# A change to a kernel

A Trainium2 kernel in raw Bass. Each change is traced through the code before it is run; then its result is given, and at the end why.

## The inputs

From the reference program:

~~~python
D_MODEL = 1024
BATCH = 1
SEQ = 1024
DEPTH = 1
DEC_BATCH = 8
DEC_SEQ = 8
PAST_LEN = 8192
PAGE_SIZE = 128
H_A = 4
DK_A = 128
DV_A = 256
W_A_QK = H_A * DK_A
W_A_V = H_A * DV_A
H_B = 8
DK_B = 128
DV_B = 128
W_B_QK = H_B * DK_B
W_B_V = H_B * DV_B
CONV_W = 4
C_CONV = 2 * W_B_QK + W_B_V
D_FF = 4 * D_MODEL
PLE_DIM = 256
MLSTM_CHUNK = 64
GDN_CHUNK = 64
EPS = 1e-6
F_BIAS_LO = 3.0
F_BIAS_HI = 6.0
IN_SIZES = (W_A_QK, W_A_QK, W_A_V, H_A, H_A, W_A_V, C_CONV, H_B, H_B, W_B_V, D_MODEL, D_MODEL)
N_IN = sum(IN_SIZES)
kernel_name = 'hybrid_mlstm_gdn_decode_step'
_drawn_inputs = setup_inputs
def setup_inputs(seed: int = 0) -> dict:
    key = jax.random.key(seed)
    ks = jax.random.split(key, 32)
    f32 = jnp.float32
    def nrm(k, shape, s):
        return (s * jax.random.normal(k, shape, dtype=f32)).astype(f32)
    dt = jnp.exp(jax.random.uniform(ks[16], (DEPTH, H_B), minval=math.log(1e-3), maxval=math.log(1e-1), dtype=f32))
    return {
        'x_prompt': nrm(ks[0], (BATCH, SEQ, D_MODEL), 1.0),
        'x_sample': nrm(ks[1], (DEC_BATCH, DEC_SEQ, D_MODEL), 1.0),
        'p_prompt': nrm(ks[2], (DEPTH, BATCH, SEQ, PLE_DIM), 1.0),
        'p_sample': nrm(ks[3], (DEPTH, DEC_BATCH, DEC_SEQ, PLE_DIM), 1.0),
        'state_mlstm_C': nrm(ks[4], (DEPTH, DEC_BATCH, H_A, DK_A, DV_A), 0.5),
        'state_mlstm_n': nrm(ks[5], (DEPTH, DEC_BATCH, H_A, DK_A), 0.5),
        'state_mlstm_m': 1.0 + nrm(ks[6], (DEPTH, DEC_BATCH, H_A), 0.5),
        'state_gdn_S': nrm(ks[7], (DEPTH, DEC_BATCH, H_B, DK_B, DV_B), 0.3),
        'state_gdn_conv': nrm(ks[8], (DEPTH, DEC_BATCH, CONV_W - 1, C_CONV), 1.0),
        'g_mix': 1.0 + nrm(ks[9], (DEPTH, D_MODEL), 0.05),
        'w_in': nrm(ks[10], (DEPTH, D_MODEL, N_IN), D_MODEL ** -0.5),
        'b_igate': nrm(ks[11], (DEPTH, H_A), 0.1),
        'b_fgate': jnp.linspace(F_BIAS_LO, F_BIAS_HI, H_A, dtype=f32)[None, :] + nrm(ks[12], (DEPTH, H_A), 0.1),
        'g_norm_a': 1.0 + nrm(ks[13], (DEPTH, W_A_V), 0.05),
        'conv_w': nrm(ks[14], (DEPTH, CONV_W, C_CONV), CONV_W ** -0.5),
        'a_log': jnp.log(jax.random.uniform(ks[15], (DEPTH, H_B), minval=1.0, maxval=16.0, dtype=f32)),
        'dt_bias': dt + jnp.log(-jnp.expm1(-dt)),
        'g_norm_b': 1.0 + nrm(ks[17], (DEPTH, DV_B), 0.05),
        'w_pa': nrm(ks[18], (DEPTH, W_A_V, D_MODEL), W_A_V ** -0.5),
        'w_pb': nrm(ks[19], (DEPTH, W_B_V, D_MODEL), W_B_V ** -0.5),
        'w_out': nrm(ks[20], (DEPTH, D_MODEL, D_MODEL), D_MODEL ** -0.5),
        'g_ffn': 1.0 + nrm(ks[21], (DEPTH, D_MODEL), 0.05),
        'w_up': nrm(ks[22], (DEPTH, D_MODEL, D_FF), D_MODEL ** -0.5),
        'w_down': nrm(ks[23], (DEPTH, D_FF, D_MODEL), D_FF ** -0.5),
        'g_ple': 1.0 + nrm(ks[24], (DEPTH, D_MODEL), 0.05),
        'w_pg': nrm(ks[25], (DEPTH, D_MODEL, D_MODEL), D_MODEL ** -0.5),
        'w_pp': nrm(ks[26], (DEPTH, PLE_DIM, D_MODEL), PLE_DIM ** -0.5),
        'g_final': 1.0 + nrm(ks[27], (D_MODEL,), 0.05),
    }
def setup_inputs(seed=0):
    import zlib
    import numpy as np
    out = dict(_drawn_inputs(seed))
    spreads = {}
    factors = {'g_norm_a': 3.872, 'g_norm_b': 3.759, 'g_ple': 30.338}
    for name, (base, spread) in spreads.items():
        noise = np.random.default_rng([zlib.crc32(name.encode()), seed]).standard_normal(out[name].shape)
        drawn = base * np.exp(spread * noise) if base else spread * noise
        out[name] = __import__('jax').numpy.asarray(drawn.astype(out[name].dtype))
    for name, factor in factors.items():
        out[name] = (out[name] * factor).astype(out[name].dtype)
    return out
~~~

## The kernel

This version passes the check below. Parts that the changes do not touch are left out, as marked.

~~~python
from contextlib import ExitStack
from math import log
import concourse.bass as bass
from concourse import mybir
F32 = mybir.dt.float32
F32R = mybir.dt.float32r
ALU = mybir.AluOpType
ACT = mybir.ActivationFunctionType
AX_X = mybir.AxisListType.X
P = 128
D = 1024
KT = D // P
SEQ = 1024
NB, NS = 8, 8
T = SEQ + NB * NS
L = 128
NC = SEQ // L
NCH = NC + 1
TP = NCH * L
GROUPS = [(0, 384), (384, 384), (768, T - 768)]
NG = len(GROUPS)
H_A, DK, DV_A = 4, 128, 256
H_B, DV_B = 8, 128
# ... lines 24 to 33 left out
O_Q, O_K, O_V = 0, 512, 1024
# ... lines 35 to 38 left out
class Event:
    def __init__(self, sem, per=1):
        self.sem, self.per = sem, per
# ... lines 42 to 46 left out
def wait(eng, ev, turn, n):
    eng.wait_ge(ev.sem, ev.at(turn, n))
class Chain:
    def __init__(self, eng, sem, per=0):
        self.eng, self.sem, self.per, self.turn, self.n = eng, sem, per, 0, 0
    def start(self, turn):
        self.turn, self.n = turn, 0
    def __call__(self, ins):
        self.n += 1
        ins.then_inc(self.sem, 1)
        self.eng.wait_ge(self.sem, self.turn * self.per + self.n)
    def end(self):
        assert self.n == self.per, (self.n, self.per)
class Banks:
    def __init__(self, tensors, slots, sem, name):
        self.tensors, self.slots = tensors, {s: i for i, s in enumerate(slots)}
        nb = len(tensors)
        self.uses = [len(range(b, len(slots), nb)) for b in range(nb)]
        self.full = [sem(f"{name}_full{b}") for b in range(nb)]
        self.took = [sem(f"{name}_taken{b}") for b in range(nb)]
# ... lines 67 to 83 left out
    def filled(self, ins, slot):
        ins.then_inc(self.full[self.slots[slot] % len(self.tensors)], 1)
    def read(self, eng, turn, slot):
        b, n = self._at(turn, slot)
        eng.wait_ge(self.full[b], n + 1)
        return self.tensors[b]
    def taken(self, eng, turn, slot):
        b, n = self._at(turn, slot)
        eng.wait_ge(self.took[b], n + 1)
    def release(self, ins, slot):
        ins.then_inc(self.took[self.slots[slot] % len(self.tensors)], 1)
# ... lines 95 to 103 left out
    return ap.unsqueeze(1).to_broadcast([ap.shape[0], n, ap.shape[1]])
# ... lines 105 to 142 stand in the diff
            for i, (a, b) in enumerate(passes):
# ... lines 144 to 158 left out
def build(nc, x_prompt, x_sample, p_prompt, p_sample, state_C, state_n, state_m, state_S, state_conv, g_mix, w_in,
# ... lines 160 to 172 left out
    def event(name, per=1):
        return Event(sem(name), per)
    def landed(name, per=1):
        return Landed(sem(name), per)
    def scratch(name, shape):
        return nc.dram_tensor(name, shape, F32, kind="Internal").ap()
    def sbuf_in(stack):
        return lambda name, shape, dt=F32: stack.enter_context(nc.sbuf_tensor(name, shape, dt))
# ... lines 181 to 186 left out
    win = w_in[0]
    with ctx:
        ctx.enter_context(nc.allow_non_contiguous_dma(reason="small vectors, loaded once"))
        keep = sbuf_in(ctx)
        psum = [ctx.enter_context(nc.psum_tensor(f"bank{b}", [P, 512], F32)) for b in range(8)]
# ... lines 192 to 211 left out
        with ExitStack() as alias:
# ... lines 213 to 218 stand in the diff
        def prologue():
            with ExitStack() as st:
                sb = sbuf_in(st)
# ... lines 222 to 225 left out
                ssq, rs = sb("ssq", [P, NCH]), sb("rs", [P, NCH])
# ... lines 227 to 244 left out
                def raw_copy(eng, half, c, copy):
                    w = rows(c)
                    eng.wait_ge(s_tr[half], c + 1)
# ... lines 248 to 251 left out
                with nc.Block() as block:
                    @block.sync
                    def _(sp):
# ... lines 255 to 262 left out
                        for o, n, q in GATES:
                            sp.dma_start(gwr[:, :, q:q + n], win[:, o:o + n].rearrange("(k p) n -> p k n", p=P)).then_inc(s_w, 16)
# ... lines 265 to 269 left out
                    def _(pool):
# ... lines 271 to 293 left out
                    def _(pe):
                        def raw(c):
# ... lines 296 to 336 left out
                    def _(act):
# ... lines 338 to 383 left out
                    def _(dve):
# ... lines 385 to 428 left out
        def gates(sb):
# ... lines 430 to 451 left out
            s_y, s_i = sem("gate_y"), sem("gate_i_moved")
# ... lines 453 to 466 left out
            class gate:
# ... lines 468 to 476 left out
                def moves(sp):
                    sp.wait_ge(s_y, NG)
                    sp.dma_start(IR[RF:RF + H_A, :], Y[RI:RI + H_A, :]).then_inc(s_i, 16)
                def stores(sp):
                    sp.wait_ge(s_m, 5)
                    sp.dma_start(m_prompt.rearrange("a b h -> h (a b)"), MLAST[RF:RF + H_A, NC - 1:NC]).then_inc(s_rows, 16)
                    sp.dma_start(m_sample[0].rearrange("b h -> h b"), MLAST[RF:RF + H_A, NC:16]).then_inc(s_rows, 16)
# ... lines 484 to 488 left out
                    sp.dma_start(ROWS_A[:, 0, :], R[3][RF:RF + H_A, :]).then_inc(s_rows, 16)
                    sp.dma_start(ROWS_A[:, 1, :], R[3][RB:RB + H_A, :]).then_inc(s_rows, 16)
                    sp.dma_start(DECS_A, DEC[RF:RF + H_A, :]).then_inc(s_rows, 16)
# ... lines 492 to 513 left out
                def product(pe):
                    for g, (o, w) in enumerate(GROUPS):
                        if g == 2:
                            pe.wait_ge(s_y, 1)
                        for k in range(KT):
                            for i, (x, y) in enumerate(((GWL, hhi), (GWH, hlo), (GWH, hhi))):
# ... lines 520 to 527 stand in the diff
                    for c in range(NCH):
# ... lines 529 to 535 left out
                def softplus(act):
                    act.wait_ge(s_b, 64)
                    act.activation(coef[RA:RA + 32, :], coef[RA:RA + 32, :], ACT.Exp).then_inc(s_coef, 1)
                    act.wait_ge(s_y, NG)
                    act.activation(A[:], Y[:], ACT.Abs).then_inc(s_act, 1)
                    act.wait_ge(s_act, 1)
                    act.activation(A[:], A[:], ACT.Exp, scale=-1.0).then_inc(s_act, 1)
# ... lines 543 to 548 left out
                def cumulated(act):
# ... lines 550 to 552 left out
                    act.activation(R[2][RF:RF + 32, 0:T], M[RF:RF + 32, :], ACT.Exp, scale=-1.0).then_inc(s_exp, 1)
# ... lines 554 to 562 left out
                def columns(act):
                    for c in range(NCH):
                        act.wait_ge(s_t, c + 1)
                        src = psum[6 + c % 2][:, 0:3 * P].rearrange("p (i q r) -> p i q r", i=3, r=32)
                        act.activation(TT[:, c], src[:, :, 1:4, 0:8], ACT.Copy).then_inc(s_tc, 1)
                def preacts(dve):
                    dve.wait_ge(s_b, 64)
                    dve.wait_ge(s_c, 4)
                    for g, (o, w) in enumerate(GROUPS):
                        dve.wait_ge(s_p, g + 1)
                        dve.tensor_scalar(Y[:, o:o + w], psum[6 + g % 2][:, 0:w], bias[:], sign[:], ALU.add, ALU.mult).then_inc(s_y, 1)
                def cumulate(dve):
# ... lines 575 to 578 left out
                    dve.wait_ge(s_y, NG)
# ... lines 580 to 597 left out
                def exponents(dve):
# ... lines 599 to 617 left out
                    for part, lo, hi, n in ((prompt, 0, NC, L), (sample, NC, 16, NS)):
                        dve.tensor_tensor(part(R[1], RF), part(R[0], RF), over_tokens(CD[f, lo:hi], n), ALU.add).then_inc(s_e, 1)
# ... lines 620 to 627 left out
                def tables(dve):
# ... lines 629 to 634 left out
                    for v, i in ((0, 0), (1, 1), (2, 2)):
                        ins = dve.tensor_copy(GTA[:, :, v, :].rearrange("p h c -> p c h"), TT[:, :, i, RF // 32 - 1, 0:H_A])
                    ins.then_inc(s_done, 1)
                    dve.wait_ge(s_done, 1)
            return gate
# ... lines 640 to 646 stand in the diff
                return [("dense", j, g) for g in range(NG)]
            def normed(j):
                return [("n", j, g) for g in range(NG)]
            def thirds(*names):
                return [(n, t) for n in names for t in range(3)]
            def order(nxt):
                slots = thirds("p1") + dense(Q_) + [("rep", 0), ("rep", 1)] + dense(V_)[:2] + normed(Q_) + dense(V_)[2:]
                if nxt:
                    slots += dense(K_)[:1] + thirds("e0") + dense(K_)[1:] + dense(Z_)[:1] + thirds("kt", "p2")
                    slots += dense(Z_)[1:2] + thirds("vt") + dense(Z_)[2:]
                else:
                    slots += dense(Z_)[:1] + thirds("e0") + dense(Z_)[1:] + thirds("kt", "p2", "vt")
                for l in range(LOW, LEVELS):
# ... lines 660 to 666 stand in the diff
            early += [("rep", 0), ("rep", 1)] + dense(K_)[2:] + thirds("e0", "kt", "p2", "vt")
            early += order(True)[order(True).index(("z", LOW, 0)):]
            FB = Banks(psum[0:3], dense(K_), sem, "b_first")
            KB0 = Banks(psum[6:8], normed(K_), sem, "b_first_norm")
            ZB = Banks(psum[3:6] + psum[0:3], early, sem, "b_zero")
            B = Banks(psum[0:6], order(True), sem, "b_main")
            LB = Banks(psum[0:6], order(False), sem, "b_last")
            SB = Banks(psum[6:8], scan, sem, "b_scan")
# ... lines 675 to 678 left out
            def read(eng, h, slot):
                banks, turn = ring(h)
                return banks.read(eng, turn, slot)
            def taken(eng, h, slot):
                banks, turn = ring(h)
                banks.taken(eng, turn, slot)
            def release(ins, h, slot):
# ... lines 686 to 695 stand in the diff
                off = sb("b_off", [P, P])
# ... lines 697 to 699 left out
                with ExitStack() as gst:
                    gate = gates(sbuf_in(gst))
# ... lines 702 to 742 left out
                onorm, oscaled = event("b_o_norms", 2), event("b_o_scaled")
# ... lines 744 to 751 left out
                with nc.Block() as block:
                    @block.sync
                    def _(sp):
                        def slab(h, j, pos, head):
                            WS.load(sp, h, pos, win[:, bass.ds(head * P + OFFS[j], P)])
                        def row(h, i):
                            sp.dma_start((GAM, EG, KB)[i][:], ROWS_B[i, bass.ds(h, 1), :].to_broadcast([P, TP])).then_inc(s_row[i].sem, 16)
# ... lines 759 to 765 left out
                            sp.dma_start(S_sample[0, :, bass.ds(h, 1)].rearrange("b a k v -> k (b a) v"), SS[:]).then_inc(s_st.sem, 16)
# ... lines 767 to 772 stand in the diff
                                wait(sp, dx, h, 3)
                                row(h + 1, 0)
# ... lines 775 to 777 left out
                            else:
                                slab(h, Z_, 3, h)
                            if scan:
# ... lines 781 to 786 stand in the diff
                                wait(sp, qd, h, 1)
                                wait(sp, gl, h, 1)
                                row(h + 1, 1)
                            if scan:
                                store_out(h - 1)
                                wait(sp, s_st, h - 1, 2)
# ... lines 793 to 798 stand in the diff
                        slab(0, Q_, 1, 0)
                        gate.moves(sp)
                        slab(0, V_, 2, 0)
                        slab(0, Z_, 3, 0)
# ... lines 803 to 815 stand in the diff
                        row(1, 1)
                        slab(1, V_, 2, 1)
# ... lines 818 to 826 left out
                    def _(pool):
# ... lines 828 to 833 stand in the diff
                            pool.memset(SM[:, l - LOW, :], 0.0).then_inc(s_mask, 1)
# ... lines 835 to 861 left out
                        def turn(h, scan, nxt):
                            if scan:
                                unit_lower(h)
                                WS.split_lo(pool, h, 3)
                            if nxt:
                                WS.split_lo(pool, h, 4)
                            wait(pool, kn, h, 2)
                            wait(pool, s_row[1], h, 1)
                            if scan:
                                SB.taken(pool, h - 1, ("o", NC))
                            pool.tensor_tensor(QD[:], QN[:], EG[:], ALU.mult).then_inc(qd.sem, 1)
# ... lines 873 to 878 stand in the diff
                        pool.memset(QDM[:], 0.0).then_inc(s_zero, 1)
# ... lines 880 to 885 left out
                    def _(pe):
                        def claim(h, slot, *needs):
                            banks, turn = ring(h)
# ... lines 889 to 903 left out
                        def whole(h, j, g, wh, pos):
                            for _ in group(h, j, g, wh, pos):
                                pass
                        def woven(h, j, g, wh, pos, steps):
                            for _ in group(h, j, g, wh, pos, (3, 6)):
                                next(steps, None)
                            next(steps, None)
# ... lines 911 to 915 left out
                        def scan_steps(h):
# ... lines 917 to 991 left out
                        def turn(h, scan, nxt):
                            steps = scan_steps(h - 1) if scan else iter(())
# ... lines 994 to 1071 left out
                        for t in range(3):
                            taken(pe, 0, ("wk", t))
                        with pe.Fori(1, H_B - 1) as h:
                            turn(h, True, True)
# ... lines 1076 to 1083 stand in the diff
                        def seq(x):
                            return x[:, HALO + SEQ:XP_LEN].rearrange("p (b t) -> p b t", t=SP_LEN)
                        def halo(h, j):
# ... lines 1087 to 1091 left out
                            act.activation(seq(XPB)[:, :, 0:HALO], TAPS[:, TAP[j], 0:24].rearrange("p (b t) -> p b t", t=HALO),
                                           ACT.Copy).then_inc(halos.sem, 1)
                        def copy_out(r, j, g):
                            a, w = GROUPS[g]
                            src = read(act, r, ("dense", j, g))
                            n = min(w, SEQ - a)
                            ins = act.activation(XPB[:, HALO + a:HALO + a + n], src[:, 0:n], ACT.Copy)
                            if n < w:
                                ins = act.activation(seq(XPB)[:, :, HALO:], src[:, n:w].rearrange("p (b t) -> p b t", t=NS), ACT.Copy)
                            release(ins, r, ("dense", j, g))
                        def first_tap(r, h, j):
# ... lines 1103 to 1108 left out
                            act.activation(CV[:, 0:CV_LEN], XPB[:, 0:CV_LEN], ACT.Copy, scale=TAPS[:, TAP[j], 24:25]).then_inc(tap0.sem, 1)
# ... lines 1110 to 1123 left out
                        def exps(r, j):
                            for g in range(NG):
                                taken(act, r, ("n", j, g))
                            act.activation(SQ[:, 0:T], SQ[:, 0:T], ACT.Exp, scale=-0.5, bias=(zero, lnq)[j][:]).then_inc(rn.sem, 1)
# ... lines 1128 to 1131 left out
                        def u_copy(h, c):
                            src = SB.read(act, h, ("u", c))
                            SB.release(act.activation(U[c % 2][:], src[:, 0:P], ACT.Copy), ("u", c))
                        def o_copy(h, c):
                            src = SB.read(act, h, ("o", c))
                            SB.release(act.activation(O[:, c * L:c * L + L], src[:, 0:P], ACT.Copy), ("o", c))
# ... lines 1138 to 1252 left out
                        def first_turn():
# ... lines 1254 to 1297 left out
                            squares(1, K_, KN)
                            levels(0, True)
                        first_turn()
# ... lines 1301 to 1312 stand in the diff
                            dve.tensor_copy(TAPS[:].unsqueeze(2), CT[:, :, bass.ds(h, 1), :]).then_inc(taps.sem, 1)
# ... lines 1314 to 1333 left out
                        def scaled_k(h):
                            wait(dve, kn, h, 1)
                            wait(dve, s_row[2], h, 1)
                            dve.tensor_tensor(KB[:], KN[:], KB[:], ALU.mult).then_inc(kb.sem, 1)
# ... lines 1338 to 1362 left out
                        def out_sums(h):
                            SB.taken(dve, h, ("o", NC))
                            dve.tensor_tensor(SQO[:], O[:], O[:], ALU.mult).then_inc(osum.sem, 1)
                            wait(dve, osum, h, 1)
                            dve.tensor_reduce(ssum[:], chunks(SQO[:]), AX_X, ALU.add).then_inc(osum.sem, 1)
# ... lines 1368 to 1441 left out
                        def split(h, pos, r, j):
                            banks, turn = ring(r)
                            WS.split_hi(dve, h, pos, banks, after=(turn, ("dense", j, NG - 1)))
                        def turn(h, scan, nxt):
# ... lines 1446 to 1464 left out
                            if scan:
                                state(h - 1, 6)
# ... lines 1467 to 1474 stand in the diff
                                conv(h, V_, i)
# ... lines 1476 to 1480 left out
                            last_states(h)
# ... lines 1482 to 1489 stand in the diff
                                for i in range(1, W):
# ... lines 1491 to 1518 left out
                        gate.cumulate(dve)
                        for i in range(1, W):
# ... lines 1521 to 1530 stand in the diff
                        scaled_k(0)
                        split(0, 4, 0, V_)
# ... lines 1533 to 1551 left out
                            turn(h, True, True)
# ... lines 1553 to 1561 stand in the diff
            E1 = DV_A + 1
            K_, Q_, VA_, VB_, OA_, OB_ = range(NJ)
# ... lines 1564 to 1582 stand in the diff
                return banks.read(eng, turn, slot)
            def taken(eng, h, slot):
                banks, turn = ring(h)
                banks.taken(eng, turn, slot)
            def release(ins, h, slot):
# ... lines 1588 to 1595 stand in the diff
                ST = sb("a_st", [P, TP])
                KW = sb("a_kw", [P, TP])
# ... lines 1598 to 1627 left out
                with nc.Block() as block:
                    @block.sync
                    def _(sp):
                        def slab(h, j):
                            e = 8 if j == 1 else 1
                            o = offset(h, j) if e == 1 else h * (P // e) + O_Q // e
                            WS.load(sp, h, j, win.rearrange("k (x e) -> k x e", e=e)[:, bass.ds(o, P // e), :])
                        def row(h, i):
                            src = ROWS_A[bass.ds(h, 1), i]
                            sp.dma_start((ROW, WIN)[i][:], src.to_broadcast([P, TP])).then_inc(s_row[i].sem, 16)
                        def store_out(h):
                            for i, n in enumerate(("ta", "tb")):
# ... lines 1640 to 1647 stand in the diff
                                wait(sp, dx, h, 3)
                                row(h + 1, 0)
                                slab(h + 1, K_)
                                wait(sp, qi, h, 1)
                                row(h + 1, 1)
# ... lines 1653 to 1666 stand in the diff
                        turn(H_A - 1, True, False)
                        store_out(H_A - 1)
                        wait(sp, s_ha, H_A - 1, 2)
# ... lines 1670 to 1689 stand in the diff
                    @block.tensor
                    def _(pe):
                        def claim(h, slot, *needs):
                            banks, turn = ring(h)
# ... lines 1694 to 1708 left out
                        def whole(r, h, j, g):
                            for _ in group(r, h, j, g):
                                pass
                        def woven(r, h, j, g, steps):
                            for _ in group(r, h, j, g, (3, 6)):
                                next(steps, None)
                            next(steps, None)
# ... lines 1716 to 1731 left out
                        def scan_steps(h):
# ... lines 1733 to 1761 left out
                        def outputs(h, t):
                            if t == 0:
                                wait(pe, hsc, h, 1)
                            for n, e in (("ta", 0), ("tb", P)):
                                bank = SB.claim(pe, h, (n, t))
                                for i in range(3):
# ... lines 1768 to 1777 stand in the diff
                                whole(h, h, OA_, g)
# ... lines 1779 to 1782 left out
                            steps = scan_steps(h)
                            for g in range(NG):
                                woven(h, h, OB_, g, steps)
                            if nxt:
                                for g in range(NG):
                                    woven(h, h + 1, K_, g, steps)
                                for g in range(NG):
                                    whole(h, h + 1, Q_, g)
# ... lines 1791 to 1807 stand in the diff
                    @block.scalar
                    def _(act):
                        def copy_out(r, j, g):
                            a, w = GROUPS[g]
                            src = read(act, r, ("dense", j, g))[:, 0:w]
                            if j < OA_:
                                ins = act.activation((K, Q, V0, V1)[j][:, a:a + w], src, ACT.Copy, scale=DK ** -0.5 if j == Q_ else 1.0)
                            else:
                                ins = act.activation(OG[j - OA_][:, a:a + w], src, ACT.Tanh, scale=0.5)
                            release(ins, r, ("dense", j, g))
# ... lines 1818 to 1836 left out
                        def row_norms(h):
                            wait(act, fin, h, NL)
                            act.activation(rr[:], rr[:], ACT.Ln).then_inc(lnr.sem, 1)
                            wait(act, lnr, h, 1)
# ... lines 1841 to 1848 stand in the diff
                                wait(act, s_st, h - 1, 4)
# ... lines 1850 to 1863 left out
                            if nxt:
                                for g in range(NG):
                                    copy_out(h, K_, g)
                                for g in range(2):
                                    copy_out(h, Q_, g)
                            row_norms(h)
                            if nxt:
# ... lines 1871 to 1879 stand in the diff
                        turn(H_A - 1, True, False)
                    @block.vector
                    def _(dve):
# ... lines 1883 to 1904 left out
                        def queries(h):
                            wait(dve, s_row[1], h, 1)
                            dve.tensor_tensor(Q[:], Q[:], WIN[:], ALU.mult).then_inc(qi.sem, 1)
                            wait(dve, qi, h, 1)
                            dve.tensor_copy(QM[:].rearrange("p (b x) -> p b x", x=P + NS)[:, :, 0:NS], sequences(Q)).then_inc(qm.sem, 1)
# ... lines 1910 to 1959 left out
                        def split(h, j, r, last):
# ... lines 1961 to 1974 stand in the diff
                            queries(h)
                            if nxt:
                                split(h + 1, K_, h, OA_)
                            for c in range(NC):
                                state(h, c, later)
                            sample_values(h)
                            if nxt:
                                split(h + 1, Q_, h, OB_)
                            sample_states(h)
                            if nxt:
                                split(h + 1, VA_, h, K_)
# ... lines 1986 to 1994 stand in the diff
                        with dve.Fori(1, H_A - 1) as h:
                            turn(h, True, True)
                        turn(H_A - 1, True, False)
                        for t in range(3):
                            out_gate(H_A - 1, t)
        def tail():
            NBLK, HALF = F_FF // D, KT // 2
            S_A, S_B = 0, KT
# ... lines 2003 to 2008 left out
            B = Banks(psum[0:6], dense, sem, "t_main")
# ... lines 2010 to 2013 left out
            with ExitStack() as st:
                sb = sbuf_in(st)
                WS = Weights(sb, sem, "t_w", per=2)
# ... lines 2017 to 2064 left out
                s_y = landed("t_y_stored", NCH)
                with nc.Block() as block:
                    @block.sync
                    def _(sp):
# ... lines 2069 to 2134 left out
                    def _(pool):
# ... lines 2136 to 2185 left out
                    def _(pe):
# ... lines 2187 to 2193 left out
                        def slab(s, j, hi, lo, kt=KT):
                            for g in range(NG):
                                group(s, j, g, hi, lo, kt)
# ... lines 2197 to 2201 left out
                        def slab_by_tile(s, j, hi, lo, need):
                            WS.ready(pe, s, j)
                            slots = [("dense", j, g) for g in range(NG)]
# ... lines 2205 to 2416 left out
                                B.release(dve.tensor_tensor(x, x, G2[:, a:a + w], ALU.add), ("dense", 0, g))
# ... lines 2418 to 2431 left out
                                B.release(dve.tensor_tensor(x, x, G2[:, a:a + w], ALU.add), ("dense", 1, g))
# ... lines 2433 to 2526 left out
                                B.release(dve.tensor_tensor(V2[:, a:a + w], src[:, 0:w], GR[:, a:a + w], ALU.mult), ("dense", j, g))
# ... lines 2528 to 2594 left out
~~~

## The check

Each version is built for the chip and then run in the instruction-level simulator with its race detector on. The run must end, and the outputs must be finite and agree with the reference within bounds. A version can fail by a data race, a semaphore race, a deadlock, NaN or inf, wrong values, a read of memory that it has not written, or a refusal by the build. The simulator fills memory that was never written with NaN and refuses most reads of bytes that still belong to an earlier tile. The race detector takes semaphore waits and drains, with what follows from them, as order. Queue order serves between TensorE's matmuls and transposes, except in the row-tile case below; on another engine it does not order a compute instruction's write after an earlier compute instruction's read, whatever the distance. It also counts as data races, when nothing orders them, two engines on one PSUM bank and 32-partition quadrant, reads included; two matmuls from different row tiles of one tiling mode into one bank and quadrant; and two Pool instructions in which different Q7 cores both read or both write the same 16 partitions, the cores being counted from each operand's start partition. A wait on an engine's compute instruction covers its earlier compute instructions. Most reads of SBUF or PSUM bytes last written under another tensor's name are refused, padding included.

## Change 1, to the kernel above

~~~diff
--- before.py
+++ after.py
@@ -105,38 +105,44 @@
 def slab_of(w, m, first=0, step=1):
     return w.rearrange("k (m s n) -> k m s n", s=step, n=P)[:, bass.ds(m, 1), first, :]
 class Weights:
-    def __init__(self, sb, sem, name, per, raw_slots=1):
-        self.per = per
+    def __init__(self, sb, sem, name, per, raw_slots=1, skip=0, split=None):
+        self.per, self.skip = per, skip
         self.rs = raw_slots
         self.raw = [sb(f"{name}_raw{s}", [P, KT, P], F32) for s in range(raw_slots)]
-        self.hi = [sb(f"{name}_hi{s}", [P, KT, P], F32R) for s in range(2)]
-        self.lo = [sb(f"{name}_lo{s}", [P, KT, P], F32R) for s in range(2)]
+        if split is None:
+            split = [[sb(f"{name}_{n}{s}", [P, KT, P], F32R) for s in range(2)] for n in ("hi", "lo")]
+        self.hi, self.lo = split
         self.landed = [sem(f"{name}_landed{s}") for s in range(raw_slots)]
         self.hi_done, self.lo_done = sem(f"{name}_hi_done"), sem(f"{name}_lo_done")
+    def count(self, h, j):
+        return h * self.per + j - self.skip
     def load(self, eng, h, j, src, kt=KT):
-        n = h * self.per + j
+        n = self.count(h, j)
         if not (isinstance(n, int) and n < self.rs):
             eng.wait_ge(self.lo_done, n - self.rs + 1)
         pattern = "(k p) a n -> p k (a n)" if len(src.shape) == 3 else "(k p) n -> p k n"
         eng.dma_start(self.raw[j % self.rs][:, 0:kt, :], src.rearrange(pattern, p=P)).then_inc(
             self.landed[j % self.rs], 16)
     def split_hi(self, dve, h, j, banks, kt=KT, after=None):
-        n = h * self.per + j
-        dve.wait_ge(self.landed[j % self.rs], (h * (self.per // self.rs) + j // self.rs + 1) * 16)
+        n = self.count(h, j)
+        dve.wait_ge(self.landed[j % self.rs], (h * (self.per // self.rs) + (j - self.skip) // self.rs + 1) * 16)
         if after is not None:
-            banks.read(dve, *after)
+            if after:
+                banks.read(dve, *after)
         elif j >= 2:
             banks.read(dve, h, ("dense", j - 2, NG - 1))
         elif not (isinstance(n, int) and n < 2):
             banks.read(dve, h - 1, ("dense", j - 2 + self.per, NG - 1))
         dve.tensor_copy(self.hi[j % 2][:, 0:kt, :], self.raw[j % self.rs][:, 0:kt, :]).then_inc(self.hi_done, 1)
     def split_lo(self, pool, h, j, kt=KT):
-        n = h * self.per + j
+        n = self.count(h, j)
         pool.wait_ge(self.hi_done, n + 1)
         pool.tensor_tensor(self.lo[j % 2][:, 0:kt, :], self.raw[j % self.rs][:, 0:kt, :],
                            self.hi[j % 2][:, 0:kt, :], ALU.subtract).then_inc(self.lo_done, 1)
     def ready(self, pe, h, j):
-        pe.wait_ge(self.lo_done, h * self.per + j + 1)
+        n = self.count(h, j) + 1
+        if not isinstance(n, int) or n > 0:
+            pe.wait_ge(self.lo_done, n)
     def product(self, pe, j, out, hi, lo, kt=KT, start=True, stop=True, first=0):
         passes = [(self.lo[j % 2], hi), (self.hi[j % 2], lo), (self.hi[j % 2], hi)]
         for k in range(first, kt):
@@ -213,6 +219,11 @@
             gwbuf = sbuf_in(alias)
             GWH = gwbuf("gw_hi", [P, KT, P], F32R)
             GWL = gwbuf("gw_lo", [P, KT, P], F32R)
+        CARRIED = 3 * TP + 4 * KT * P
+        with ExitStack() as alias:
+            cbuf = sbuf_in(alias)
+            CK, CQ, CV0 = (cbuf(n, [P, TP]) for n in ("c_k", "c_q", "c_v0"))
+            CW = [[cbuf(f"c_{n}{s}", [P, KT, P], F32R) for s in range(2)] for n in ("hi", "lo")]
         RI, RF, RA, RB = 0, 32, 64, 96
         GATES = ((O_I, H_A, RI), (O_F, H_A, RF), (O_A, H_B, RA), (O_BETA, H_B, RB))
         ROOTS = [[(P, slice(0, 3))], [(P, slice(3, 6))], [(P, slice(6, NC)), (NB * NS, slice(NC, NCH))]]
@@ -520,8 +531,8 @@
                                 ins = pe.matmul(psum[6 + g % 2][:, 0:w], x[:, k, :], y[:, k, o:o + w],
                                                 start=(k == 0 and i == 0), stop=(k == KT - 1 and i == 2))
                         ins.then_inc(s_p, 1)
-                def taken(pe):
-                    pe.wait_ge(s_y, NG)
+                def taken(eng):
+                    eng.wait_ge(s_y, NG)
                 def turned(pe):
                     pe.wait_ge(s_exp, 9)
                     pe.wait_ge(s_e, 8)
@@ -640,7 +651,8 @@
         def delta():
             OFFS = (O_QKV + H_B * DK, O_QKV, O_QKV + 2 * H_B * DK, O_Z)
             TAP = (1, 0, 2)
-            K_, Q_, V_, Z_ = range(4)
+            K_, Q_, V_, Z_, AK_, AQ_, AV_ = range(7)
+            NEXT = {AK_: (H_B - 1, 4), AQ_: (H_B, 1), AV_: (H_B, 2)}
             S8, NB8 = 8, P // 8
             LOW = 3
             def dense(j):
@@ -660,7 +672,7 @@
                     slots += [("z", l, t) for t in range(3)] + [("e", l, t) for t in range(3)]
                     slots += [("d", l, t) for t in range(3)] if l < LEVELS - 1 else []
                     slots += normed(K_) if nxt and l == LOW else []
-                return slots + thirds("wk")
+                return slots + thirds("wk") + ([] if nxt else dense(AK_) + dense(AQ_) + dense(AV_))
             scan = [(n, c) for c in range(NCH) for n in (("u", "s", "o") if c < NC else ("u", "o", "s0", "s1"))] + \
                    [("turn", t) for t in range(3)]
             early = dense(Q_) + dense(V_) + dense(Z_)[:2] + normed(Q_) + thirds("p1") + dense(Z_)[2:] + dense(K_)[:2]
@@ -686,10 +698,11 @@
                 ring(h)[0].release(ins, slot)
             with ExitStack() as st:
                 sb = sbuf_in(st)
+                sb("b_carried", [P, CARRIED])
+                KN, QN, VS = CK, CQ, CV0
+                WS = Weights(sb, sem, "b_w", per=4, split=CW)
                 XPB = sb("b_xp", [P, XP_LEN])
                 CV = sb("b_cv", [P, XP_LEN])
-                WS = Weights(sb, sem, "b_w", per=4)
-                KN, QN, VS = (sb(n, [P, TP]) for n in ("b_k", "b_q", "b_v"))
                 TAPS = sb("b_taps", [P, 3, 28])
                 HG = sb("b_hg", [P, 4, NCH])
                 SM = sb("b_sm", [P, LEVELS - LOW, P])
@@ -767,6 +780,9 @@
                         def store_out(h):
                             SB.taken(sp, h, ("turn", 2))
                             sp.dma_start(HB[bass.ds(h, 1)].rearrange("a p t -> p (a t)"), HBT[:, 0:T]).then_inc(s_hb.sem, 16)
+                        def ahead(j):
+                            o = {AK_: O_K, AQ_: O_Q, AV_: O_V}[j]
+                            WS.load(sp, *NEXT[j], win[:, o:o + P])
                         def turn(h, scan, nxt):
                             if nxt:
                                 slab(h, K_, 3, h + 1)
@@ -781,6 +797,8 @@
                                 store_state(h - 1)
                             if nxt:
                                 slab(h + 1, Q_, 1, h + 1)
+                            else:
+                                ahead(AK_)
                             if scan:
                                 store_samples(h - 1)
                             if nxt:
@@ -793,6 +811,10 @@
                                 samples(h)
                             if nxt:
                                 slab(h + 1, V_, 2, h + 1)
+                            else:
+                                ahead(AQ_)
+                                ahead(AV_)
+                                WS.load(sp, H_B, 3, win[:, O_V + P:O_V + 2 * P])
                         slab(0, K_, 0, 0)
                         gate.loads(sp)
                         sp.dma_start(gb[:], g_norm_b.rearrange("a n -> n a")).then_inc(s_gb, 16)
@@ -803,13 +825,13 @@
                         gate.stores(sp)
                         for i in (0, 2, 1):
                             row(0, i)
+                        slab(0, K_, 4, 1)
                         sp.wait_ge(gate.done, 1)
                         samples(0)
                         wait(sp, dx, 0, 3)
                         row(1, 0)
                         read(sp, 0, ("p1", 2))
                         row(1, 2)
-                        slab(0, K_, 4, 1)
                         slab(1, Q_, 1, 1)
                         wait(sp, qd, 0, 1)
                         wait(sp, gl, 0, 1)
@@ -828,6 +850,7 @@
                         gate.zeros(pool)
                         WS.split_lo(pool, 0, 0)
                         WS.split_lo(pool, 0, 1)
+                        gate.taken(pool)
                         for x in (KN, QN, VS):
                             pool.memset(x[:, T:TP], 0.0).then_inc(s_mask, 1)
                         for l in range(LOW, LEVELS):
@@ -873,6 +896,9 @@
                             if nxt:
                                 WS.split_lo(pool, h + 1, 1)
                                 WS.split_lo(pool, h + 1, 2)
+                            else:
+                                for n in ((h, 4), (h + 1, 1), (h + 1, 2), (h + 1, 3)):
+                                    WS.split_lo(pool, *n)
                         WS.split_lo(pool, 0, 3)
                         pool.wait_ge(gate.done, 1)
                         pool.memset(WKM[:], 0.0).then_inc(s_zero, 1)
@@ -1076,8 +1102,15 @@
                         for t in range(3):
                             taken(pe, H_B - 2, ("wk", t))
                         turn(H_B - 1, True, False)
-                        for _ in scan_steps(H_B - 1):
+                        steps = scan_steps(H_B - 1)
+                        for j in (AK_, AQ_):
+                            for g in range(NG):
+                                woven(H_B - 1, j, g, *NEXT[j], steps)
+                        whole(H_B - 1, AV_, 0, *NEXT[AV_])
+                        for _ in steps:
                             pass
+                        for g in range(1, NG):
+                            whole(H_B - 1, AV_, g, *NEXT[AV_])
                         scan_turn(H_B - 1)
                     @block.scalar
                     def _(act):
@@ -1301,12 +1334,23 @@
                         with act.Fori(1, H_B - 1) as h:
                             turn(h, True, True)
                         turn(H_B - 1, True, False)
-                        for c in range(NCH):
-                            u_copy(H_B - 1, c)
-                            o_copy(H_B - 1, c)
+                        def ahead(j, g):
+                            a, w = GROUPS[g]
+                            src = read(act, H_B - 1, ("dense", j, g))
+                            ins = act.activation((KN, QN, VS)[j - AK_][:, a:a + w], src[:, 0:w], ACT.Copy,
+                                                 scale=DK ** -0.5 if j == AQ_ else 1.0)
+                            release(ins, H_B - 1, ("dense", j, g))
+                        for n in range(2 * NCH):
+                            (u_copy, o_copy)[n % 2](H_B - 1, n // 2)
+                            if n % 3 == 2:
+                                ahead(AK_ + n // 9, n // 3 % 3)
                         out_logs(H_B - 1)
+                        wait(act, onorm, H_B - 1, 1)
                         out_exps(H_B - 1)
+                        ahead(AV_, 0)
                         out_scale(H_B - 1)
+                        for g in range(1, NG):
+                            ahead(AV_, g)
                     @block.vector
                     def _(dve):
                         def new_taps(h):
@@ -1467,8 +1511,7 @@
                                 state(h - 1, 7)
                                 sample_update(h - 1)
                             expand(h)
-                            if nxt:
-                                split(h, 4, h, V_)
+                            split(h, 4, h, V_)
                             if scan:
                                 out_sums(h - 1)
                             for i in range(1, W):
@@ -1482,8 +1525,7 @@
                             unit(h, Q_, QN)
                             if scan:
                                 out_gate(h - 1)
-                            if nxt:
-                                split(h + 1, 1, h, K_)
+                            split(h + 1, 1, h, K_ if nxt else Z_)
                             keys(h, scan)
                             scores(h)
                             if nxt:
@@ -1521,10 +1563,10 @@
                             conv(0, K_, i)
                         split(0, 2, -1, K_)
                         gate.exponents(dve)
+                        split(0, 3, 0, Q_)
                         unit(0, K_, KN)
                         for i in range(1, W):
                             conv(0, Q_, i)
-                        split(0, 3, 0, Q_)
                         dve.wait_ge(s_mask, MASKS)
                         gate.tables(dve)
                         exponents(0)
@@ -1553,9 +1595,12 @@
                         turn(H_B - 1, True, False)
                         for c in range(NC):
                             state(H_B - 1, c)
+                            if c == 4:
+                                split(H_B, 2, H_B - 1, AK_)
                         sample_update(H_B - 1)
+                        out_sums(H_B - 1)
                         sample_state(H_B - 1)
-                        out_sums(H_B - 1)
+                        split(H_B, 3, H_B - 1, AQ_)
                         out_gate(H_B - 1)
         def mlstm():
             NJ = 6
@@ -1564,19 +1609,18 @@
             def dense(j):
                 return [("dense", j, g) for g in range(NG)]
             def order(nxt):
-                slots = dense(VA_) + dense(VB_)
+                slots = dense(VB_)
                 for t in range(3):
                     slots += [("dense", OA_, t)] + [(n, t) for n in ("kt", "va", "vb", "p")]
-                return slots + dense(OB_) + (dense(K_) + dense(Q_) if nxt else [])
+                return slots + dense(OB_) + (dense(K_) + dense(Q_) + dense(VA_) if nxt else [])
             scan = [(n, c) for c in range(NC) for n in ("c", "num")] + [("num", NC)] + [("cs", b) for b in range(NB)]
             turn_ = [(n, t) for t in range(3) for n in ("ta", "tb")]
-            FB = Banks(psum[0:6], dense(K_) + dense(Q_), sem, "a_first")
             B = Banks(psum[0:6], order(True), sem, "a_main")
             LB = Banks(psum[0:6], order(False), sem, "a_last")
             SB = Banks(psum[6:8], scan + turn_, sem, "a_scan")
             def ring(h):
-                if isinstance(h, int) and h in (-1, H_A - 1):
-                    return (FB if h < 0 else LB), 0
+                if isinstance(h, int) and h == H_A - 1:
+                    return LB, 0
                 return B, h
             def read(eng, h, slot):
                 banks, turn = ring(h)
@@ -1588,8 +1632,10 @@
                 ring(h)[0].release(ins, slot)
             with ExitStack() as st:
                 sb = sbuf_in(st)
-                WS = Weights(sb, sem, "a_w", per=NJ, raw_slots=2)
-                K, Q, V0, V1 = (sb(n, [P, TP]) for n in ("a_k", "a_q", "a_v0", "a_v1"))
+                sb("a_carried", [P, CARRIED])
+                K, Q, V0 = CK, CQ, CV0
+                WS = Weights(sb, sem, "a_w", per=NJ, raw_slots=2, skip=VB_ + 1, split=CW)
+                V1 = sb("a_v1", [P, TP])
                 OG = [sb(f"a_o{i}", [P, T]) for i in range(2)]
                 ROW, WIN = sb("a_row", [P, TP]), sb("a_win", [P, TP])
                 DECS, DALL = sb("a_dec", [P, 16]), sb("a_decs", [P, H_A * 16])
@@ -1640,8 +1686,8 @@
                                 SB.taken(sp, h, (n, 2))
                                 sp.dma_start(HA[bass.ds(h, 1), i].rearrange("a p t -> p (a t)"), HT[i][:, 0:T]).then_inc(s_ha.sem, 16)
                         def turn(h, later, nxt):
-                            slab(h, OA_)
                             if later:
+                                slab(h, OA_)
                                 store_out(h - 1)
                             slab(h, OB_)
                             if nxt:
@@ -1653,14 +1699,11 @@
                                 slab(h + 1, Q_)
                                 slab(h + 1, VA_)
                                 slab(h + 1, VB_)
-                        slab(0, K_)
+                        slab(0, OA_)
+                        row(0, 0)
                         sp.dma_start(ga[:], g_norm_a[0].rearrange("(m p) -> p m", p=P)).then_inc(s_ga, 16)
-                        slab(0, Q_)
-                        for i in range(2):
-                            row(0, i)
+                        row(0, 1)
                         sp.dma_start(DALL[:], DECS_A.rearrange("h c -> (h c)").unsqueeze(0).to_broadcast([P, H_A * 16])).then_inc(s_dec, 16)
-                        slab(0, VA_)
-                        slab(0, VB_)
                         turn(0, False, True)
                         with sp.Fori(1, H_A - 1) as h:
                             turn(h, True, True)
@@ -1670,20 +1713,17 @@
                         wait(sp, s_st, H_A - 1, 4)
                     @block.gpsimd
                     def _(pool):
-                        WS.split_lo(pool, 0, K_)
                         for x in (K, Q, V0, V1):
                             pool.memset(x[:, T:TP], 0.0).then_inc(s_init, 1)
                         pool.memset(QM[:], 0.0).then_inc(s_init, 1)
                         pool.memset(VT[:, :, DV_A:E1], 1.0).then_inc(s_init, 1)
-                        def turn(h, nxt):
-                            for j in (VB_, OA_, OB_):
+                        def turn(h, nxt, later=True):
+                            for j in (VB_, OA_, OB_) if later else (OA_, OB_):
                                 WS.split_lo(pool, h, j)
                             if nxt:
                                 for j in (K_, Q_, VA_):
                                     WS.split_lo(pool, h + 1, j)
-                        WS.split_lo(pool, 0, Q_)
-                        WS.split_lo(pool, 0, VA_)
-                        turn(0, True)
+                        turn(0, True, False)
                         with pool.Fori(1, H_A - 1) as h:
                             turn(h, True)
                         turn(H_A - 1, False)
@@ -1768,10 +1808,13 @@
                                     ins = pe.transpose(bank[:, i * L:i * L + L], NUM[:, 3 * t + i, e:e + P], ident[:])
                                 SB.filled(ins, (n, t))
                         def turn(h, later, nxt):
-                            for g in range(NG):
-                                whole(h, h, VA_, g)
-                                if later:
+                            if later:
+                                for g in range(NG):
+                                    whole(h - 1, h, VA_, g)
                                     outputs(h - 1, g)
+                                if not nxt:
+                                    for g in range(NG):
+                                        taken(pe, h - 1, ("dense", VA_, g))
                             for g in range(NG):
                                 whole(h, h, VB_, g)
                             for g in range(NG):
@@ -1791,17 +1834,10 @@
                             else:
                                 for _ in steps:
                                     pass
-                        for j in (K_, Q_):
-                            for g in range(NG):
-                                whole(-1, 0, j, g)
                         pe.wait_ge(s_init, 6)
-                        for g in range(NG):
-                            taken(pe, -1, ("dense", Q_, g))
                         turn(0, False, True)
                         with pe.Fori(1, H_A - 1) as h:
                             turn(h, True, True)
-                        for g in range(NG):
-                            taken(pe, H_A - 2, ("dense", Q_, g))
                         turn(H_A - 1, True, False)
                         for t in range(3):
                             outputs(H_A - 1, t)
@@ -1841,8 +1877,9 @@
                             act.activation(rr[:], rr[:], ACT.Exp, scale=-0.5).then_inc(lnr.sem, 1)
                         def turn(h, later, nxt):
                             weights(h)
-                            for g in range(NG):
-                                copy_out(h, VA_, g)
+                            if later:
+                                for g in range(NG):
+                                    copy_out(h - 1, VA_, g)
                             for g in range(NG):
                                 copy_out(h, VB_, g)
                             if later:
@@ -1871,9 +1908,6 @@
                                 copy_out(h, Q_, 2)
                             store_states(h)
                         states(0)
-                        for j in (K_, Q_):
-                            for g in range(NG):
-                                copy_out(-1, j, g)
                         turn(0, False, True)
                         with act.Fori(1, H_A - 1) as h:
                             turn(h, True, True)
@@ -1961,14 +1995,17 @@
                             banks, turn = ring(r)
                             WS.split_hi(dve, h, j, banks, after=(turn, ("dense", last, NG - 1)))
                         def turn(h, later, nxt):
-                            split(h, VB_, h - 1, Q_)
                             if later:
+                                split(h, VB_, h - 1, Q_)
                                 wait(dve, og, h - 1, 1)
                             exponents(h)
                             if later:
                                 for t in range(3):
                                     out_gate(h - 1, t)
-                            split(h, OA_, h, VA_)
+                            if later:
+                                split(h, OA_, h - 1, VA_)
+                            else:
+                                WS.split_hi(dve, h, OA_, None, after=())
                             split(h, OB_, h, VB_)
                             for t in range(3):
                                 matrices(h, t)
@@ -1986,9 +2023,6 @@
                             row_sums(h)
                             gates(h)
                             scaled(h)
-                        WS.split_hi(dve, 0, K_, FB)
-                        WS.split_hi(dve, 0, Q_, FB)
-                        split(0, VA_, -1, K_)
                         dve.wait_ge(s_ga, 16)
                         dve.wait_ge(s_dec, 16)
                         turn(0, False, True)
~~~

### Trace

1. The hunks, in order.
   - `Weights` gains `skip`, `split` and `count`, an empty `after` and a guarded `ready`.
   - CK, CQ, CV0 and CW are given addresses at the alias base.
   - `taken(eng)` is generalised.
   - The delta stage gains slots AK_, AQ_, AV_ at the end of LB. KN, QN, VS and the split weights become the carried tensors.
   - SP gains four loads at the end. `slab(0,K_,4,1)` moves up.
   - Pool gains `gate.taken` and four `split_lo`.
   - PE weaves AK and AQ into the last scan, then AV. ACT gains `ahead`. DVE gains splits and has some reordered.
   - The mLSTM stage drops FB, moves VA to the end of ring h, uses `skip=4`, and drops the first K, Q, VA and VB loads.

2. Do the carried addresses agree? CARRIED = 3·1152 + 4·1024 = 7552 words = 30208 B. The tensors are 3·4608 + 4·4096 = 30208 B. Both stages reserve this amount first (`b_carried`, `a_carried`), so the names CK to CW lie inside the reservation. KN/K, QN/Q and VS/V0 are the same tensor objects, so a read in the second stage carries the writer's name. The buffers only change place, so the space grows by almost nothing.

3. GWH and GWL occupy bytes 0 to 8191 and now lie under CK (0 to 4607) and CQ. Can a carried write strike the gate product? Pool's `memset(x[:, T:TP])` follows `gate.taken(pool)`, `s_y >= 3`. Each `s_y` increment follows `dve.wait_ge(s_p, g + 1)`, and `s_p` is put on the last matmul of the group. KN's data come after conv(0,K_), behind `gate.cumulate`, which waits `s_y >= NG`. Ordered. Could that Pool wait form a cycle? The splits Pool runs before it are (0,0) and (0,1), and the printed gate product asks nothing of the memsets after it.

4. The moved `slab(0,K_,4,1)` waits `lo_done >= 4`, so for split_lo(0,3). Pool runs that before its `gate.done` wait. DVE's `split(0,3,0,Q_)` now precedes unit K and needs dense Q group 2, which is first in ZB (psum 3 to 5). Z was loaded before `gate.stores`. The SP steps after the moved load are not needed by any of these. No cycle.

5. Last delta turn, h = 7. Loads number 29 to 35: (7,1), (7,2), (7,3) = Z, (7,4) = AK, (8,1) = AQ, (8,2) = AV, (8,3) = VB.
   - AK waits `lo_done >= 32`, AQ 33, AV 34, VB 35. Landed targets are (n+1)·16.
   - Pool splits (7,3), then after QD runs (7,4), (8,1), (8,2), (8,3), which is count order.
   - DVE's split(7,4) waits dense V; slot 0 last held V. split(8,1) waits Z; slot 1 last held Z.
   - AQ's load comes after `store_out(6)`, whose turn slots precede `split(8,1)` through `out_gate(6)`. It also needs lo(7,4), for which Pool needs `kn` 2, and unit Q is ahead of that split. That resolves without a cycle.

6. The PE tail: `woven` yields at k = 3 and 6 and steps once more at the end, three steps a group. ACT makes 18 copies with `ahead` after n = 2, 5, 8, 11, 14, 17.
   - At two steps a chunk, AK0 fills before step 3, AK1 before step 6, AK2 before step 9, the `u` of chunk 4. ACT reads them after copies 3, 6 and 9.
   - DVE's split(8,2) follows state(4) and AK group 2, both available once AQ group 0 has begun. AQ does not need it. AV does, and comes after AQ.
   - `scan_steps` is left out; 18 copies against 18 woven steps fits this reading.

7. Banks: LB ends with nine dense slots over six banks, so AV g takes the bank of AK g, released at n = 2, 5, 8. AV 1 and 2 come after the remaining steps. Their copies stand after `out_scale`, which AV does not need, and `scan_turn` is on psum 6 and 7. No bank is claimed before its release.

8. Do ACT's writes of KN, QN, VS race with readers of head 7? In the loop, turn(h) rebuilds QN and VS while scan(h−1) runs, and KN was already rebuilt for head h in turn(h−1), so the scan cannot depend on them. PE's reads in turn(7) precede AK in the queue. Pool's `QD = QN·EG` precedes split_lo(7,4), on which AK waits. Other readers feed transposes and scores already consumed by PE. ACT waits on the AK bank, so the chain is transitive.

9. `out_sums` now precedes `sample_state`: it waits `("o", NC)`, released by ACT at n = 17, before ACT's later waits. The added `wait(act, onorm, 7, 1)` targets 15; the event has two increments a turn and it stands between `out_logs` and `out_exps`. The increment itself is in a left-out line, but it matches that pair. `split(8,3)` waits AQ group 2 and VB's landing, and VB's load waits lo(8,2). Fine.

10. mLSTM counts with skip 4: OA(0) n=0, OB n=1, K(1) n=2, Q 3, VA 4, VB 5. Landed targets: OA 16 on semaphore 0, OB 16 on 1, K(1) (3−2+1)·16 = 32, Q 32, VA 48, VB 48 (−1//2 = −1), OA(1) 64. Every one equals the loads made on its semaphore. `ready(0,VB_)` gives 0 and skips; VB's halves sit in slot 1 from delta's j = 3, and 3 % 2 = 1 here too. Those writes finished in the earlier block. OA writes slot 0, last AV, also finished. K is unscaled and Q is scaled by DK^-0.5, as `copy_out` does.

11. Rings: order(True) is still 30 slots, five a bank. VA of head h+1 takes indexes 27 to 29, banks 3 to 5. Before LB, PE takes VA's releases; banks 0 to 2 last held Q, and ACT copies Q before VA, so waiting on VA covers those reads. `split(h,OA_,h-1,VA_)` and `split(h,VB_,h-1,Q_)` name the last users of slots 0 and 1. Does the last `taken` deadlock? ACT copies VA after `weights(3)`, and DVE's `exponents(3)` stands before `out_gate`, so neither needs PE's later work.

12. The waits for V0, K and Q before the transposes are in left-out lines. ACT's copy order is VA then VB, so a wait on VB would cover VA; those lines do not decide anything here. `pe.wait_ge(s_init, 6)` still guards the padding memsets, and removing FB's `taken` loses no bank user, since the block boundary precedes.

13. No fault was followed to a failure. The riskiest access is ACT's write of AK into KN during the last scan; it closes through `src = read(act, H_B - 1, ("dense", j, g))`, behind PE's use and Pool's split_lo(7,4). What remains uncertain is the left-out scan steps and mLSTM claims. The forecast is a pass.

Verdict before the run: it passes the check (chance of passing: 79 in 100).

### Result

The version passed the check.

## Why change 1 passed

A near version read memory that it had not written, or went out of bounds:

~~~text
RuntimeError: Attempt to read data for sbuf tensor a_w_lo1 (id: 110) accessed memory that's potentially conflicting with
  - b_w_lo1 (line 185, 
~~~

From that version to this one (the hunks that bear on the fault; 5 others are left out):

~~~diff
--- before.py
+++ after.py
@@ -106,10 +106,11 @@
     return w.rearrange("k (m s n) -> k m s n", s=step, n=P)[:, bass.ds(m, 1), first, :]
 class Weights:
-    def __init__(self, sb, sem, name, per, raw_slots=1, skip=0):
+    def __init__(self, sb, sem, name, per, raw_slots=1, skip=0, split=None):
         self.per, self.skip = per, skip
         self.rs = raw_slots
-        self.hi = [sb(f"{name}_hi{s}", [P, KT, P], F32R) for s in range(2)]
-        self.lo = [sb(f"{name}_lo{s}", [P, KT, P], F32R) for s in range(2)]
         self.raw = [sb(f"{name}_raw{s}", [P, KT, P], F32) for s in range(raw_slots)]
+        if split is None:
+            split = [[sb(f"{name}_{n}{s}", [P, KT, P], F32R) for s in range(2)] for n in ("hi", "lo")]
+        self.hi, self.lo = split
         self.landed = [sem(f"{name}_landed{s}") for s in range(raw_slots)]
         self.hi_done, self.lo_done = sem(f"{name}_hi_done"), sem(f"{name}_lo_done")
@@ -219,4 +220,9 @@
             GWH = gwbuf("gw_hi", [P, KT, P], F32R)
             GWL = gwbuf("gw_lo", [P, KT, P], F32R)
+        CARRIED = 3 * TP + 4 * KT * P
+        with ExitStack() as alias:
+            cbuf = sbuf_in(alias)
+            CK, CQ, CV0 = (cbuf(n, [P, TP]) for n in ("c_k", "c_q", "c_v0"))
+            CW = [[cbuf(f"c_{n}{s}", [P, KT, P], F32R) for s in range(2)] for n in ("hi", "lo")]
         RI, RF, RA, RB = 0, 32, 64, 96
         GATES = ((O_I, H_A, RI), (O_F, H_A, RF), (O_A, H_B, RA), (O_BETA, H_B, RB))
@@ -693,6 +699,7 @@
             with ExitStack() as st:
                 sb = sbuf_in(st)
-                KN, QN, VS = (sb(n, [P, TP]) for n in ("b_k", "b_q", "b_v"))
-                WS = Weights(sb, sem, "b_w", per=4)
+                sb("b_carried", [P, CARRIED])
+                KN, QN, VS = CK, CQ, CV0
+                WS = Weights(sb, sem, "b_w", per=4, split=CW)
                 XPB = sb("b_xp", [P, XP_LEN])
                 CV = sb("b_cv", [P, XP_LEN])
@@ -1627,6 +1633,7 @@
             with ExitStack() as st:
                 sb = sbuf_in(st)
-                K, Q, V0 = (sb(n, [P, TP]) for n in ("a_k", "a_q", "a_v0"))
-                WS = Weights(sb, sem, "a_w", per=NJ, raw_slots=2, skip=VB_ + 1)
+                sb("a_carried", [P, CARRIED])
+                K, Q, V0 = CK, CQ, CV0
+                WS = Weights(sb, sem, "a_w", per=NJ, raw_slots=2, skip=VB_ + 1, split=CW)
                 V1 = sb("a_v1", [P, TP])
                 OG = [sb(f"a_o{i}", [P, T]) for i in range(2)]
~~~

The riskiest point is data crossing from the delta stage to the mLSTM stage. The delta block's last split, `WS.load(sp, H_B, 3, win[:, O_V + P:O_V + 2 * P])` followed by the `(h + 1, 3)` entry of Pool's split loop, leaves head 0's VB halves in slot 3 % 2 = 1. The mLSTM product reads them without reloading: `ready(0, VB_)` computes 3 − 4 + 1 = 0 and skips its wait.

The checker's rule, which the section on the check states, is that most reads of bytes last written under another tensor's name are refused. The passing version hands one list of tensors to both stages, `split=CW`, so writer and reader share the name. `sb("b_carried", ...)` and `sb("a_carried", ...)` keep the other tensors of their own stage off those 30208 bytes.

The near version built `{name}_hi` and `{name}_lo` separately in each stage. Its message names `a_w_lo1` and `b_w_lo1`, exactly the slot-1 low half that `product` reads first. K, Q and V0 were also separately named there, as `a_k` against `b_k`, so K and Q would likely be refused too; not run. Both near stages printed the same order of tensors, so the bytes probably coincide; the refusal then concerns names rather than values.

On a chip. No chip run of this version is shown, and a pass in the simulator leaves that open.

The trace in hindsight. The forecast was right. Step 2 decided it: "KN/K, QN/Q and VS/V0 are the same tensor objects, so a read in the second stage carries the writer's name". For the split halves, where the near version failed, step 1 says that they "become the carried tensors", and step 10 adds that VB's halves sit in slot 1. Step 5 is false in "Last delta turn, h = 7. Loads number 29 to 35": 29 and 30 are issued by turn 6 through `slab(h + 1, Q_, 1, h + 1)` and `slab(h + 1, V_, 2, h + 1)`, and turn 7 issues 31 to 35. The other counts recompute, 30208 bytes and landed targets 16, 32, 48, 64 among them. Steps 6, 9 and 12 rested on left-out lines; the result settles, for the simulator, that scan steps, `onorm` and the V0 waits fit.

To carry over. When one stage leaves data in SBUF for a later stage, check that both use the same tensor object and that each stage reserves its whole range; most reads of bytes last written under another name are refused by this checker, even where the addresses are equal.
